# A change to a kernel

A Trainium2 kernel in Tile for eight cores. Each change is traced through the code before it is run; then its result is given, and at the end why.

## The inputs

From the reference program:

~~~python
D_MODEL = 1024
BATCH = 1
SEQ = 1024
DEPTH = 1
N_MEM = 256
ML_HEADS = 4
ML_DIM = 1024
ML_HEAD_DIM = ML_DIM // ML_HEADS
ML_CHUNK = 128
HG_EXPAND = 128
HG_DIM = 1024
HG_HEADS = HG_DIM // HG_EXPAND
HG_VDIM = HG_DIM // HG_HEADS
HG_CHUNK = 64
X_HEADS = 4
X_HEAD_DIM = D_MODEL // X_HEADS
D_FF = 2816
CONV_W = 3
EPS = 1e-6
IN_SPLITS = (2 * ML_DIM, ML_DIM, ML_DIM, 4 * ML_HEADS,
             HG_DIM, HG_DIM, HG_DIM, HG_DIM, HG_DIM,
             D_MODEL, D_MODEL)
IN_DIM = 4 * ML_DIM + 4 * ML_HEADS + 5 * HG_DIM + 2 * D_MODEL
kernel_name = "hybrid_mlstm_hgrn2_gated_merge_encoder"
_drawn_inputs = setup_float32
def setup_float32(seed: int = 0) -> dict:
    key = jax.random.key(0)
    ks = jax.random.split(key, 26)
    f32 = jnp.float32
    def nrm(k, shape, scale):
        return jax.random.normal(k, shape, f32) * scale
    def gain(k, shape):
        return 1.0 + 0.02 * jax.random.normal(k, shape, f32)
    fbias_mask = jnp.array([0.0, 1.0, 0.0, 1.0], f32)[:, None]
    ml_gate_b = (fbias_mask * jnp.linspace(3.0, 6.0, ML_HEADS, dtype=f32)[None, :])[None] \
        + nrm(ks[6], (DEPTH, 4, ML_HEADS), 0.1)
    return {
        "x": nrm(ks[0], (BATCH, SEQ, D_MODEL), 1.0),
        "mem": nrm(ks[1], (BATCH, N_MEM, D_MODEL), 1.0),
        "norm_mix_g": gain(ks[2], (DEPTH, D_MODEL)),
        "w_in": nrm(ks[3], (DEPTH, D_MODEL, IN_DIM), D_MODEL ** -0.5),
        "ml_conv_w": nrm(ks[4], (DEPTH, CONV_W, 2 * ML_DIM), CONV_W ** -0.5),
        "ml_conv_b": nrm(ks[5], (DEPTH, 2 * ML_DIM), 0.02),
        "ml_gate_b": ml_gate_b,
        "ml_norm_g": gain(ks[7], (DEPTH, ML_DIM)),
        "hg_lb": nrm(ks[8], (2, DEPTH + 1, HG_DIM), 0.1),
        "hg_norm_g": gain(ks[9], (DEPTH, HG_DIM)),
        "w_branch_m": nrm(ks[10], (DEPTH, ML_DIM, D_MODEL), ML_DIM ** -0.5),
        "w_branch_h": nrm(ks[11], (DEPTH, HG_DIM, D_MODEL), HG_DIM ** -0.5),
        "w_out": nrm(ks[12], (DEPTH, D_MODEL, D_MODEL), D_MODEL ** -0.5),
        "norm_x_g": gain(ks[13], (DEPTH, D_MODEL)),
        "norm_mem_g": gain(ks[14], (DEPTH, D_MODEL)),
        "w_q_x": nrm(ks[15], (DEPTH, D_MODEL, D_MODEL), D_MODEL ** -0.5),
        "w_kv_x": nrm(ks[16], (DEPTH, D_MODEL, 2 * D_MODEL), D_MODEL ** -0.5),
        "w_o_x": nrm(ks[17], (DEPTH, D_MODEL, D_MODEL), D_MODEL ** -0.5),
        "norm_ffn_g": gain(ks[18], (DEPTH, D_MODEL)),
        "w_up": nrm(ks[19], (DEPTH, D_MODEL, 2 * D_FF), D_MODEL ** -0.5),
        "ffn_conv_w": nrm(ks[20], (DEPTH, CONV_W, D_FF), CONV_W ** -0.5),
        "ffn_conv_b": nrm(ks[21], (DEPTH, D_FF), 0.02),
        "w_down": nrm(ks[22], (DEPTH, D_FF, D_MODEL), D_FF ** -0.5),
        "norm_final_g": gain(ks[23], (D_MODEL,)),
    }
def setup_float32(seed=0):
    import zlib
    import numpy as np
    out = dict(_drawn_inputs(seed))
    spreads = {}
    factors = {'norm_mix_g': 3.933,
     'ml_conv_b': 64.0,
     'ml_norm_g': 21.671,
     'hg_lb': 8.0,
     'hg_norm_g': 8.0,
     'norm_x_g': 8.0,
     'norm_mem_g': 8.0,
     'norm_ffn_g': 14.424,
     'ffn_conv_b': 19.316,
     'norm_final_g': 8.441}
    for name, (base, spread) in spreads.items():
        noise = np.random.default_rng([zlib.crc32(name.encode()), seed]).standard_normal(out[name].shape)
        drawn = base * np.exp(spread * noise) if base else spread * noise
        out[name] = __import__('jax').numpy.asarray(drawn.astype(out[name].dtype))
    for name, factor in factors.items():
        out[name] = (out[name] * factor).astype(out[name].dtype)
    return out
def setup_inputs():
    return {k: jnp.asarray(v).astype(jnp.bfloat16) for k, v in setup_float32(0).items()}
~~~

## The kernel

This version passes the check below. Parts that the changes do not touch are left out, as marked.

~~~python
from concourse import mybir
import concourse.bass as bass
from concourse.masks import make_identity
DEBUG = False
DUMPED = []
F = mybir.dt.float32
B = mybir.dt.bfloat16
H = mybir.dt.float16
I32 = mybir.dt.int32
A = mybir.AluOpType
AF = mybir.ActivationFunctionType
AX = mybir.AxisListType
ALL8 = ("core_a", "core_b", "hbm")
GRP = [list(range(8))]
EPS = 1e-6
NEG = -1.0e30
def input_shard_spec():
    return {
        "ml_norm_g": (None, ("core_a", "core_b")),
        "hg_norm_g": (None, ALL8),
        "hg_lb": (None, None, ALL8),
    }
class K:
    pass
def rsqrt_pool(g, out, v):
    g.nc.gpsimd.tensor_tensor(out, v, g.mhalf[:, 0 : out.shape[1]], A.pow)
def setup_consts(g):
    nc, cp = g.nc, g.cp
    g.idb = cp.tile([128, 128], B, name="idb")
    make_identity(nc, g.idb[:])
    g.idh = cp.tile([128, 128], H, name="idh")
    make_identity(nc, g.idh[:])
    g.idf = cp.tile([128, 128], F, name="idf")
    make_identity(nc, g.idf[:])
    g.mhalf = cp.tile([128, 16], F, name="mhalf")
    nc.vector.memset(g.mhalf[:], -0.5)
    g.onesf = cp.tile([128, 128], F, name="onesf")
    nc.vector.memset(g.onesf[:], 1.0)
    g.le = cp.tile([128, 128], F, name="le")
    g.ge = cp.tile([128, 128], F, name="ge")
    nc.gpsimd.affine_select(out=g.le[:], in_=g.onesf[:], pattern=[[1, 128]], compare_op=A.is_ge, fill=0.0, base=0, channel_multiplier=-1)
    nc.gpsimd.affine_select(out=g.ge[:], in_=g.onesf[:], pattern=[[-1, 128]], compare_op=A.is_ge, fill=0.0, base=0, channel_multiplier=1)
    g.zrow = cp.tile([1, 1], F, name="zrow")
    nc.vector.memset(g.zrow[:], 0.0)
    off = g.vpar * 64
    g.esel = cp.tile([128, 64], F, name="esel")
    nc.vector.tensor_copy(g.esel[:], g.idf[:, bass.ds(off, 64)])
    g.mown = []
    for d, m in ((0, g.le), (1, g.ge)):
        t = cp.tile([128, 64], F, name=f"mown{d}")
        nc.vector.tensor_scalar(t[:], m[:, bass.ds(off, 64)], -NEG, NEG, A.mult, A.add)
        g.mown.append(t)
def load_params(g, part):
    nc, cp, ins = g.nc, g.cp, g.ins
    v = lambda n: ins[n].rearrange("a (r c) -> (a r) c", c=128)
    if part == 0:
        rowa = cp.tile([8, 128], B, name="rowa")
        nc.sync.dma_start(out=rowa[:], in_=v("norm_mix_g"))
        pb = ps_tile(g)[:].bitcast(B)[:, 0:8]
        nc.tensor.transpose(pb, rowa[:], g.idb[0:8, 0:8])
        t = cp.tile([128, 8], F, name="gmix")
        nc.vector.tensor_copy(t[:], pb)
        g.ng = {"mix": t}
        return
    rows = cp.tile([64, 128], B, name="rows")
    lb4 = ins["hg_lb"].rearrange("a b c -> (a b) c")
    nc.sync.dma_start(out=rows[0:4], in_=lb4)
    nc.sync.dma_start(out=rows[4:6], in_=v("ml_norm_g"))
    hd2 = g.shd * 2
    cw = ins["ml_conv_w"].rearrange("a j (r c) -> (a r) j c", c=128)
    for i in range(2):
        for j in range(3):
            nc.sync.dma_start(out=rows[6 + 8 * i + 2 * j : 8 + 8 * i + 2 * j], in_=cw[bass.ds(hd2 + 8 * i, 2), j])
        nc.sync.dma_start(out=rows[12 + 8 * i : 14 + 8 * i], in_=v("ml_conv_b")[bass.ds(hd2 + 8 * i, 2)])
    for i, n in enumerate(("norm_mem_g", "norm_x_g", "norm_ffn_g")):
        nc.sync.dma_start(out=rows[22 + 8 * i : 30 + 8 * i], in_=v(n))
    g.gb = cp.tile([128, 16], B, name="gb")
    nc.sync.dma_start(out=g.gb[:], in_=ins["ml_gate_b"].rearrange("a g h -> a (g h)").to_broadcast([128, 16]))
    g.hgn = cp.tile([128, 128], B, name="hgn")
    nc.sync.dma_start(out=g.hgn[:], in_=ins["hg_norm_g"][:, :].to_broadcast([128, 128]))
    g.rows = rows
def make_params(g):
    nc, cp, rows = g.nc, g.cp, g.rows
    pb = ps_tile(g, "g")[:].bitcast(B)[:, 0:46]
    nc.tensor.transpose(pb, rows[0:46], g.idb[0:46, 0:46])
    g.prm = cp.tile([128, 46], F, name="prm")
    nc.vector.tensor_copy(g.prm[:], pb)
    p = g.prm
    g.lb = cp.tile([128, 2], F, name="lb")
    dlt = cp.tile([128, 2], F, name="dlt")
    lbv = p[:, 0:4].rearrange("p (a b) -> p a b", b=2)
    nc.vector.tensor_tensor(dlt[:], lbv[:, :, 0], lbv[:, :, 1], A.subtract)
    nc.scalar.activation(g.lb[:], dlt[:], AF.Sigmoid)
    g.olb = cp.tile([128, 2], F, name="olb")
    nc.vector.tensor_scalar(g.olb[:], g.lb[:], -1.0, 1.0, A.mult, A.add)
    g.nolb = cp.tile([128, 2], F, name="nolb")
    nc.vector.tensor_scalar(g.nolb[:], g.lb[:], 1.0, -1.0, A.mult, A.add)
    g.ng.update({"mem": p[:, 22:30], "x": p[:, 30:38], "ffn": p[:, 38:46]})
def norm_transpose(g, tiles, dst, gain, n_tok, pool, jt=("t2k", 2), xt=("xh", 8), ptag="ps"):
    nc = g.nc
    n = len(tiles)
    ss = pool.tile([128, n], F, tag="nss", bufs=4, name="nss")
    rs = pool.tile([128, n], F, tag="nrs", bufs=4, name="nrs")
    xn = []
    for i, t in enumerate(tiles):
        jk = pool.tile([128, 1024], B, tag=jt[0], bufs=jt[1], name=jt[0])
        if i % 2 == 0:
            nc.scalar.activation(jk[:], t, AF.Square, accum_out=ss[:, i : i + 1])
        else:
            nc.vector.scalar_tensor_tensor(jk[:], t, 1.0, t, A.mult, A.mult, accum_out=ss[:, i : i + 1])
    nc.vector.tensor_scalar(ss[:], ss[:], 1.0 / 1024, EPS, A.mult, A.add)
    rsqrt_pool(g, rs[:], ss[:])
    for i, t in enumerate(tiles):
        xh = pool.tile([128, 1024], H, tag=xt[0], bufs=xt[1], name=xt[0])
        nc.vector.tensor_scalar(xh[:], t, rs[:, i : i + 1], None, A.mult)
        xn.append(xh)
    for k in range(8):
        pt = ps_tile(g, ptag)
        pb = pt[:].bitcast(H)
        for i, t in enumerate(xn):
            nc.tensor.transpose(pb[:, i * 128 : (i + 1) * 128], t[:, k * 128 : (k + 1) * 128], g.idh[:])
        if k % 2 == 0:
            nc.vector.tensor_scalar(dst(k), pb[:, 0 : n * 128], gain[:, k : k + 1], None, A.mult)
        else:
            nc.scalar.activation(dst(k), pb[:, 0 : n * 128], AF.Copy, scale=gain[:, k : k + 1])
def ps_tile(g, tag="ps"):
    return g.pp.tile([128, 512], F, tag=tag, bufs=g.psb[tag], name=tag)
def proj_T(g, w, c0, rhs_of, n):
    pt = ps_tile(g)
    for k in range(8):
        g.nc.tensor.matmul(pt[:, 0:n], w[:, k, c0 : c0 + 128], rhs_of(k), start=k == 0, stop=k == 7)
    return pt
def dump(g, name, ap):
    if not DEBUG:
        return
    DUMPED.append("dbg_" + name)
    t = g.nc.dram_tensor("dbg_" + name, list(ap.shape), ap.dtype)
    g.nc.sync.dma_start(out=t[:], in_=ap)
def kernel(tc, ins, outs):
    nc = tc.nc
    g = K()
    g.nc, g.tc, g.ins, g.outs = nc, tc, ins, outs
    g.spid = nc.sync.partition_id()
    g.vpid = nc.vector.partition_id()
    g.shd = g.spid // 2
    g.vhd = g.vpid // 2
    g.vpar = g.vpid % 2
    g.gpar = nc.gpsimd.partition_id() % 2
    with tc.sbuf_pool(name="cp", bufs=1) as cp, tc.sbuf_pool(name="wp", bufs=1) as wp:
        g.cp, g.wp = cp, wp
        g.kvr = cp.tile([128, 8, 512], H, name="kvr")
        g.rg = cp.tile([128, 8, 256], H, name="rg")
        g.ry = cp.tile([128, 8, 256], H, name="ry")
        g.W = {}
        g.w2cm = None
        phase1(g)
        phase2(g)
        g.w2cm.__exit__(None, None, None)
def phase1(g):
    nc, tc, ins = g.nc, g.tc, g.ins
    with tc.psum_pool(name="pp1", bufs=6) as pp, tc.sbuf_pool(name="p1", bufs=1) as p1:
        g.pp, g.p1 = pp, p1
        g.psb = {"ps": 3, "h": 2, "g": 1}
        z_cm = tc.sbuf_pool(name="zp", bufs=1, side="right")
        zp = z_cm.__enter__()
        g.zp = zp
        x_cm = tc.sbuf_pool(name="xp", bufs=1)
        xp = x_cm.__enter__()
        g.xp = xp
        xt = []
        for i in range(4):
            t = xp.tile([128, 2, 1024], B, tag="xt", bufs=4, name="xt")
            nc.sync.dma_start(out=t[:], in_=ins["x"][0, i * 256 : (i + 1) * 256, :].rearrange("(b p) c -> p b c", p=128))
            xt += [t[:, 0], t[:, 1]]
        setup_consts(g)
        load_params(g, 0)
        win = ins["w_in"][0].rearrange("(k p) c -> p k c", p=128)
        c128 = g.spid * 128
        h256 = g.shd * 256
        def wload(src, tag, bufs, w):
            t = zp.tile([128, 8, w], B, tag=tag, bufs=bufs, name=tag)
            o = 0
            for s, n in src:
                nc.sync.dma_start(out=t[:, :, o : o + n], in_=s)
                o += n
            return t
        wff = wload([(win[:, :, bass.ds(c128 + 5136, 128)], 128)], "w2", 3, 128)
        wfb = wload([(win[:, :, bass.ds(c128 + 6160, 128)], 128)], "w2", 3, 128)
        wg = wload([(win[:, :, 4096:4112], 16)], "wg", 1, 16)
        whq = wload([(win[:, :, bass.ds(c128 + 4112, 128)], 128)], "w2", 3, 128)
        load_params(g, 1)
        wig = wload([(win[:, :, bass.ds(c128 + 7184, 128)], 128), (win[:, :, bass.ds(c128 + 8208, 128)], 128)], "w4", 4, 256)
        wk = wload([(win[:, :, bass.ds(h256 + 1024, 256)], 256)], "w4", 4, 256)
        wv = wload([(win[:, :, bass.ds(h256 + 2048, 256)], 256)], "w4", 4, 256)
        wgt = wload([(win[:, :, bass.ds(c128 + 9232, 128)], 128), (win[:, :, bass.ds(c128 + 10256, 128)], 128)], "w4", 4, 256)
        wq = wload([(win[:, :, bass.ds(h256, 256)], 256)], "w4", 4, 256)
        wo = wload([(win[:, :, bass.ds(h256 + 3072, 256)], 256)], "w4", 4, 256)
        mt = xp.tile([128, 2, 1024], B, name="mt")
        nc.sync.dma_start(out=mt[:], in_=ins["mem"][0].rearrange("(b p) c -> p b c", p=128))
        wkvs = ins["w_kv_x"][0].rearrange("(k p) c -> p k c", p=128)
        wkv = wload([(wkvs[:, :, bass.ds(c128, 128)], 128), (wkvs[:, :, bass.ds(c128 + 1024, 128)], 128)], "w4", 4, 256)
        load_w(g, "w_branch_m", g.wp)
        t_cm = tc.sbuf_pool(name="tp", bufs=1, side="right")
        tp = t_cm.__enter__()
        g.tp = tp
        z = zp.tile([128, 8, 1096], H, name="z")
        nc.gpsimd.memset(z[:, :, 0:1], 0.0)
        nc.gpsimd.memset(z[:, :, 1025:1096], 0.0)
        sig = [tp.tile([128, 1024], F, tag="sig", bufs=3, name="sig") for _ in range(2)]
        for hh in range(2):
            norm_transpose(g, xt[hh * 4 : hh * 4 + 4], lambda k: z[:, k, 1 + hh * 512 : 513 + hh * 512], g.ng["mix"], 512, xp)
            for s, w in zip(sig, (wff, wfb)):
                pt = proj_T(g, w, 0, lambda k: z[:, k, 1 + hh * 512 : 513 + hh * 512], 512)
                nc.scalar.activation(s[:, hh * 512 : hh * 512 + 512], pt[:], AF.Sigmoid)
        dump(g, "z", z[:])
        make_params(g)
        mn = zp.tile([128, 8, 256], H, name="mn")
        norm_transpose(g, [mt[:, 0], mt[:, 1]], lambda k: mn[:, k, :], g.ng["mem"], 256, xp, ptag="g")
        x_cm.__exit__(None, None, None)
        off = g.gpar * 64
        zq = zp.tile([128, 8, 8, 66], H, name="zq")
        for k in range(8):
            src = z[:, k, bass.ds(off, 1024)].rearrange("p (s t) -> p s t", t=128)[:, :, 0:66]
            nc.gpsimd.tensor_copy(zq[:, k], src)
        gp = ps_tile(g)
        for b in range(8):
            for k in range(8):
                nc.tensor.matmul(gp[:, b * 16 : b * 16 + 16], z[:, k, 1 + b * 128 : 129 + b * 128], wg[:, k, :], start=k == 0, stop=k == 7)
        g4 = p1.tile([128, 8, 4], F, name="g4")
        gpv = gp[:, 0:128].rearrange("p (b q h) -> p b q h", b=8, q=4)
        gbv = g.gb[:].rearrange("p (q h) -> p q h", q=4)
        nc.vector.tensor_tensor(g4[:], gpv[:, :, :, bass.ds(g.vhd, 1)].rearrange("p b q h -> p b (q h)"), gbv[:, :, bass.ds(g.vhd, 1)].rearrange("p q h -> p (q h)").unsqueeze(1).to_broadcast([128, 8, 4]), A.add)
        xg = g4[:].rearrange("p b (d q) -> p q d b", q=2)
        ax = p1.tile([128, 2, 8], F, name="ax")
        nc.vector.scalar_tensor_tensor(ax[:], xg[:, 1], -1.0, xg[:, 1], A.mult, A.max)
        sg = p1.tile([128, 2, 8], F, name="sg")
        nc.scalar.activation(sg[:], ax[:], AF.Sigmoid)
        lsg = p1.tile([128, 2, 8], F, name="lsg")
        nc.scalar.activation(lsg[:], sg[:], AF.Ln)
        lf = p1.tile([128, 2, 8], F, name="lf")
        nc.vector.scalar_tensor_tensor(lf[:], xg[:, 1], 0.0, lsg[:], A.min, A.add)
        Pf, kh = [], []
        for d in range(2):
            s = sig[d]
            kk = p1.tile([128, 1024], H, name=f"kh{d}")
            nc.vector.tensor_scalar(kk[:], s[:], g.nolb[:, d : d + 1], g.olb[:, d : d + 1], A.mult, A.add)
            nc.scalar.activation(s[:], s[:], AF.Ln, bias=g.lb[:, d : d + 1], scale=g.olb[:, d : d + 1])
            P = p1.tile([128, 1025], F, name=f"P{d}")
# ... lines 249 to 252 left out
        qh = p1.tile([128, 1024], H, name="qh")
        for hh in range(2):
            pt = proj_T(g, whq, 0, lambda k: z[:, k, 1 + hh * 512 : 513 + hh * 512], 512)
            th = tp.tile([128, 512], H, tag="th", bufs=3, name="th")
            nc.scalar.activation(th[:], pt[:], AF.Tanh, scale=0.5)
            nc.vector.scalar_tensor_tensor(qh[:, hh * 512 : hh * 512 + 512], th[:], 1.0, pt[:], A.add, A.mult)
        vh = p1.tile([128, 8, 128], H, name="vh")
        gg = p1.tile([128, 8, 128], H, name="gg")
        for b2 in range(4):
# ... lines 262 to 267 left out
            th = tp.tile([128, 2, 128], H, tag="th", bufs=3, name="th")
            nc.scalar.activation(th[:], pv[:, :, 128:256], AF.Tanh, scale=0.5)
            nc.vector.scalar_tensor_tensor(gg[:, 2 * b2 : 2 * b2 + 2], th[:], 1.0, pv[:, :, 128:256], A.add, A.mult)
        nc.gpsimd.tensor_tensor(gg[:], gg[:], g.hgn[:].unsqueeze(1).to_broadcast([128, 8, 128]), A.mult)
        ysend = p1.tile([128, 8, 256], H, name="ysend")
        ml_gates(g, g4, lf)
        h_cm = tc.sbuf_pool(name="hgp", bufs=2, reuse_waits="tile")
        hp = h_cm.__enter__()
        hg = hgrn(g, hp, Pf, kh, qh, vh, gg, ysend)
        next(hg)
        ml_proj(g, z, zq, wk, wq, wv, "k")
        next(hg)
        ml_proj(g, z, zq, wk, wq, wv, "v")
        gsend = tp.tile([128, 8, 256], H, tag="sig", bufs=3, name="sig")
        for gi in range(2):
            for hh in range(2):
                pt = proj_T(g, wgt, gi * 128, lambda k: z[:, k, 1 + hh * 512 : 513 + hh * 512], 512)
                th = tp.tile([128, 4, 128], H, tag="th", bufs=3, name="th")
                nc.scalar.activation(th[:], pt[:].rearrange("p (s t) -> p s t", t=128), AF.Tanh, scale=0.5)
                nc.vector.tensor_scalar(gsend[:, hh * 4 : hh * 4 + 4, gi * 128 : gi * 128 + 128], th[:], 0.5, 0.5, A.mult, A.add)
        with tc.collective(replica_groups=GRP, shared_outs=[g.rg[:]], sems=1) as cc:
            (s,) = cc.sems
            inc = cc.remote_dma_broadcast_einops(g.rg[:], gsend[:], remote_sem=s, rearrange="R p S f -> S p R f")
            cc.wait_inc(s, inc, acquire=[g.rg[:]])
        next(hg)
        ml_proj(g, z, zq, wk, wq, wv, "q")
        og = p1.tile([128, 2, 512], H, name="og")
        for ct in range(2):
            pt = proj_T(g, wo, ct * 128, lambda k: zq[:, k, :, 1:65], 512)
            th = tp.tile([128, 512], H, tag="th", bufs=3, name="th")
            nc.scalar.activation(th[:], pt[:], AF.Tanh, scale=0.5)
            nc.vector.tensor_scalar(og[:, ct], th[:], 1.0, g.prm[:, 4 + ct : 5 + ct], A.add, A.mult)
        next(hg)
        kv_proj(g, mn, wkv)
        for _ in hg:
            pass
        h_cm.__exit__(None, None, None)
        t_cm.__exit__(None, None, None)
        z_cm.__exit__(None, None, None)
        g.w2cm = tc.sbuf_pool(name="w2p", bufs=5, side="right", reuse_waits="tile")
        g.w2p = g.w2cm.__enter__()
# ... lines 309 to 312 left out
        with tc.collective(replica_groups=GRP, shared_outs=[g.ry[:]], sems=1) as cc:
            (s,) = cc.sems
            inc = cc.remote_dma_broadcast_einops(g.ry[:], ysend[:], remote_sem=s, rearrange="R p S f -> S p R f")
            cc.wait_inc(s, inc, acquire=[g.ry[:]])
        up = ins["w_up"][0].rearrange("(k p) c -> p k c", p=128)
        for n in ("w_o_x", "up0"):
            t = g.w2p.tile([128, 8, 1024], B, tag="v", name="v")
            nc.gpsimd.tensor_copy(t[0:1, 0, 0:1], g.ry[0:1, 0, 0:1])
            src = up[:, :, 2816:3840] if n == "up0" else ins[n][0].rearrange("(k p) c -> p k c", p=128)
            nc.sync.dma_start(out=t[:], in_=src)
            g.W[n] = t
        g.UP0 = g.W["up0"]
# ... lines 325 to 327 left out
def load_w(g, name, pool, sl=None, tag="w"):
    t = pool.tile([128, 8, 1024], B, tag=tag, name=tag)
    src = g.ins[name][0].rearrange("(k p) c -> p k c", p=128)
    if sl is not None:
        src = sl(src)
    kk, cc = src.shape[1], src.shape[2]
    g.nc.sync.dma_start(out=t[:, 0:kk, 0:cc], in_=src)
    g.W[name] = t
    return t
def ml_proj(g, z, zq, wk, wq, wv, part):
    nc, p1 = g.nc, g.p1
    prm = g.prm
    def taps(shp):
        return [g.tp.tile(shp, H, tag="t2h", bufs=8, name="t2h") for _ in range(3)]
    def silu2(y, dst):
        nc.vector.tensor_tensor(y[1][:], y[1][:], y[0][:], A.add)
        nc.vector.tensor_tensor(y[1][:], y[1][:], y[2][:], A.add)
        nc.scalar.activation(y[0][:], y[1][:], AF.Tanh, scale=0.5)
        nc.vector.tensor_scalar(y[0][:], y[0][:], 1.0, None, A.add)
        nc.vector.tensor_tensor(dst, y[0][:], y[1][:], A.mult)
    if part == "k":
        g.kT = p1.tile([128, 2, 1024], H, name="kT")
        for ct in range(2):
            y = taps([128, 1024])
            c = lambda j: prm[:, 14 + 2 * j + ct : 15 + 2 * j + ct]
            nc.vector.memset(y[0][:, 0:1], 0.0)
            nc.vector.memset(y[2][:, 1023:1024], 0.0)
            for hh in range(2):
                pt = proj_T(g, wk, ct * 128, lambda k: z[:, k, 1 + hh * 512 : 513 + hh * 512], 512)
                o = hh * 512
                nc.scalar.activation(y[1][:, o : o + 512], pt[:], AF.Identity, scale=c(1), bias=prm[:, 20 + ct : 21 + ct])
                n = 512 - hh
                nc.scalar.activation(y[0][:, o + 1 : o + 1 + n], pt[:, 0:n], AF.Copy, scale=c(0))
                f = 1 - hh
                nc.scalar.activation(y[2][:, o - 1 + f : o + 511], pt[:, f:512], AF.Copy, scale=c(2))
            silu2(y, g.kT[:, ct, :])
    elif part == "q":
        g.qT = p1.tile([128, 2, 512], H, name="qT")
        for ct in range(2):
            y = taps([128, 8, 64])
            c = lambda j: prm[:, 6 + 2 * j + ct : 7 + 2 * j + ct]
            for hh in range(2):
                pt = proj_T(g, wq, ct * 128, lambda k: zq[:, k, hh * 4 : hh * 4 + 4, :], 264)
                pv = pt[:, 0:264].rearrange("p (s t) -> p s t", t=66)
                hs = slice(hh * 4, hh * 4 + 4)
                nc.scalar.activation(y[1][:, hs, :], pv[:, :, 1:65], AF.Identity, scale=c(1), bias=prm[:, 12 + ct : 13 + ct])
                nc.scalar.activation(y[0][:, hs, :], pv[:, :, 0:64], AF.Copy, scale=c(0))
                nc.scalar.activation(y[2][:, hs, :], pv[:, :, 2:66], AF.Copy, scale=c(2))
            silu2(y, g.qT[:, ct, :].rearrange("p (s t) -> p s t", t=64))
    else:
        g.vx = p1.tile([128, 8, 260], H, name="vx")
        nc.gpsimd.memset(g.vx[:, :, 256:257], 1.0)
        for b2 in range(4):
            pt = ps_tile(g)
            for b in (2 * b2, 2 * b2 + 1):
                for k in range(8):
                    nc.tensor.matmul(pt[:, (b % 2) * 256 : (b % 2) * 256 + 256], z[:, k, 1 + b * 128 : 129 + b * 128], wv[:, k, :], start=k == 0, stop=k == 7)
            nc.scalar.copy(g.vx[:, 2 * b2 : 2 * b2 + 2, 0:256], pt[:].rearrange("p (b x) -> p b x", b=2))
def hgrn(g, hp, Pf, kh, qh, vh, gg, ysend):
    nc = g.nc
    C80 = 80.0
    o_ps = [g.pp.tile([128, 4, 128], F, tag="o", bufs=2, name="o") for _ in range(2)]
    Kt = [hp.tile([128, 8, 4, 64], B, tag=f"Kt{d}", bufs=1, name=f"Kt{d}") for d in range(2)]
    att = [hp.tile([128, 8, 128], B, tag=f"att{d}", bufs=1, name=f"att{d}") for d in range(2)]
    dec = []
    for d in range(2):
        nc.gpsimd.memset(Kt[d][:], 0.0)
        nc.gpsimd.memset(att[d][:], 0.0)
        pv = Pf[d][:, 0:1024].rearrange("p (c t) -> p c t", t=128)[:, :, 0]
        pn = Pf[d][:, 1:1025].rearrange("p (c t) -> p c t", t=128)[:, :, 127]
        dd = hp.tile([128, 8], F, tag=f"dec{d}", bufs=1, name=f"dec{d}")
# ... lines 399 to 403 left out
    for step, (d, hf) in enumerate(((0, 0), (1, 1), (0, 1), (1, 0))):
        P = Pf[d]
        eng = nc.vector if step < 2 else nc.gpsimd
        t0 = hf * 512
        so = 1 - d
# ... lines 409 to 417 left out
        def arg(ref, nblk, blk, eng):
            a = hp.tile([128, 512], F, tag="arg", bufs=3, name="arg")
            eng.tensor_tensor(a[:].rearrange("p (c t) -> p c t", t=blk), seq.rearrange("p (c t) -> p c t", t=blk), ref.unsqueeze(2).to_broadcast([128, nblk, blk]), A.subtract)
            return a
        def ex(src, scale, shp):
            e = hp.tile(shp, B, tag="ex", bufs=3, name="ex")
            nc.scalar.activation(e[:], src, AF.Exp, scale=scale)
            return e
        a = arg(r16, 32, 16, eng)
        nc.vector.tensor_scalar(a[:], a[:], C80, -C80, A.min, A.max)
        e = ex(a[:], sgn, [128, 512])
        Qt = hp.tile([128, 512], B, tag="Qt", name="Qt")
        nc.vector.tensor_tensor(Qt[:], e[:], q, A.mult)
        ak = hp.tile([128, 8, 160], F, tag="ak", bufs=1, name="ak")
# ... lines 432 to 445 left out
        ek = hp.tile([128, 8, 160], B, tag="ek", bufs=1, name="ek")
        nc.scalar.activation(ek[:], ak[:], AF.Exp, scale=-sgn)
        k4 = kk.rearrange("p (c t) -> p c t", t=64)
        for i, (o, n, lo, hi) in enumerate(segs):
            nc.vector.tensor_tensor(Kt[d][:, :, i, lo:hi], ek[:, :, o : o + n], k4[:, :, lo:hi], A.mult)
        a = arg(pr, 4, 128, nc.gpsimd)
        av = a[:].rearrange("p (c h t) -> p c h t", h=2, t=64)
        qv = q.rearrange("p (c h t) -> p c h t", h=2, t=64)
# ... lines 454 to 456 left out
        Kx = hp.tile([128, 4, 64], B, tag="Kx", name="Kx")
        nc.vector.tensor_tensor(Kx[:], e[:], kv[:, :, kh_], A.mult)
        e = ex(av[:, :, qh_], sgn, [128, 4, 64])
        Qx = hp.tile([128, 4, 64], B, tag="Qx", name="Qx")
        nc.vector.tensor_tensor(Qx[:], e[:], qv[:, :, qh_], A.mult)
        a0 = arg(p0, 4, 128, nc.gpsimd)
        a1 = arg(pe, 4, 128, nc.gpsimd)
        eq = ex(a0[:] if d == 0 else a1[:], sgn, [128, 512])
        Qc = hp.tile([128, 512], B, tag="Qc", name="Qc")
        nc.vector.tensor_tensor(Qc[:], eq[:], q, A.mult)
        ed = ex(a1[:] if d == 0 else a0[:], -sgn, [128, 512])
        Kd = hp.tile([128, 512], B, tag="Kd", name="Kd")
        nc.vector.tensor_tensor(Kd[:], ed[:], kk, A.mult)
        pt = ps_tile(g, "h")
# ... lines 471 to 478 left out
        msk = (g.le if d == 0 else g.ge)[:].bitcast(I32).rearrange("p (h t) -> p h t", h=2)
        for hh in range(2):
            ps_ = slice(hh * 64, hh * 64 + 64)
            nc.vector.copy_predicated(ad[ps_, :, hh], msk[ps_, hh].unsqueeze(1).to_broadcast([64, 4, 64]), pv[ps_, :, hh])
        ps_ = slice(kh_ * 64, kh_ * 64 + 64)
        nc.scalar.copy(ad[ps_, :, qh_], pv[ps_, :, qh_])
        pt = ps_tile(g, "h")
        pb = pt[:].bitcast(B)
        for c in range(4):
            nc.tensor.transpose(pb[:, c * 128 : c * 128 + 128], Kd[:, c * 128 : c * 128 + 128], g.idb[:])
        kdn = hp.tile([128, 4, 128], B, tag="kdn", name="kdn")
        nc.scalar.copy(kdn[:], pb[:, 0:512].rearrange("p (c t) -> p c t", t=128))
        up = ps_tile(g, "h")
        for c in range(4):
            nc.tensor.matmul(up[:, c * 128 : c * 128 + 128], kdn[:, c, :], vh[:, hf * 4 + c, :], start=True, stop=True)
        order = range(4) if d == 0 else range(3, -1, -1)
        for c in order:
# ... lines 496 to 502 left out
            if has_state:
                Sb = hp.tile([128, 128], B, tag=f"Sb{d}", bufs=3, name=f"Sb{d}")
                nc.scalar.copy(Sb[:], S32[d][:])
                nc.tensor.matmul(ot, Qc[:, c * 128 : c * 128 + 128], Sb[:], start=False, stop=last and c == order[3])
            Sn = hp.tile([128, 128], F, tag=f"S{d}", bufs=3, name=f"S{d}")
# ... lines 508 to 513 left out
    for hf in range(2):
        ss = hp.tile([128, 4], F, tag="hss", name="hss")
        for c in range(4):
            jk = hp.tile([128, 128], B, tag="hjk", name="hjk")
            nc.scalar.activation(jk[:], o_ps[hf][:, c, :], AF.Square, accum_out=ss[:, c : c + 1])
        nc.vector.tensor_scalar(ss[:], ss[:], 1.0 / 32, 16 * EPS, A.mult, A.add)
        rs = hp.tile([128, 4], F, tag="hrs", name="hrs")
        rsqrt_pool(g, rs[:], ss[:])
        y = hp.tile([128, 4, 128], H, tag="hy", name="hy")
        pt = ps_tile(g, "h")
        pb = pt[:].bitcast(H)
        for c in range(4):
            nc.vector.scalar_tensor_tensor(y[:, c, :], o_ps[hf][:, c, :], rs[:, c : c + 1], gg[:, hf * 4 + c, :], A.mult, A.mult)
            nc.tensor.transpose(pb[:, c * 128 : c * 128 + 128], y[:, c, :], g.idh[:])
        nc.vector.tensor_copy(ysend[:, hf * 4 : hf * 4 + 4, 128:256], pb[:, 0:512].rearrange("p (c t) -> p c t", t=128))
def ml_gates(g, g4, lf):
    nc = g.nc
    mp = g.p1
    off = g.vpar * 64
    g.acol, g.mbc, g.ad = [], [], []
    g.emo = mp.tile([128, 8], F, name="emo")
    for d in range(2):
        tri = g.le if d == 0 else g.ge
        pt = ps_tile(g, "g")
        nc.tensor.matmul(pt[:, 0:8], tri[:], lf[:, d, :], start=True, stop=True)
        nc.tensor.matmul(pt[:, 8:16], g.onesf[:], lf[:, d, :], start=True, stop=True)
        tot = mp.tile([128, 8], F, name=f"tot{d}")
        nc.vector.tensor_copy(tot[:], pt[:, 8:16])
        inc = mp.tile([128, 8], F, name=f"inc{d}")
        rv = (lambda t: t[:, :]) if d == 0 else (lambda t: t[:, ::-1])
        nc.vector.tensor_tensor_scan(rv(inc), g.onesf[:, 0:8], rv(tot), 0.0, A.mult, A.add)
        nc.vector.tensor_tensor(inc[:], inc[:], tot[:], A.subtract)
        Bn = mp.tile([128, 8], F, name=f"Bn{d}")
        nc.vector.tensor_tensor(Bn[:], inc[:], pt[:, 0:8], A.add)
        a = mp.tile([128, 8], F, name=f"acol{d}")
        nc.vector.tensor_tensor(a[:], g4[:, :, 2 * d], Bn[:], A.subtract)
        g.acol.append(a)
        Mr = g.tp.tile([1, 1024], F, tag="sig", bufs=3, name="sig")
        rows = g.tp.tile([1, 1024], F, tag="sig", bufs=3, name="sig")
        for hh in range(2):
            pr = ps_tile(g, "g")
            for b in range(4):
                nc.tensor.matmul(pr[0:1, b * 128 : b * 128 + 128], a[:, hh * 4 + b : hh * 4 + b + 1], g.idf[:], start=True, stop=True)
            nc.scalar.copy(rows[:, hh * 512 : hh * 512 + 512], pr[0:1, :])
        z1 = g.zrow[:].to_broadcast([1, 1024])
        nc.vector.tensor_tensor_scan(rv(Mr), rv(rows), z1, 0.0, A.max, A.max)
        Mo = g.tp.tile([1, 8, 64], F, tag="sig", bufs=3, name="sig")
        nc.vector.tensor_copy(Mo[:], Mr[:].rearrange("p (s t) -> p s t", t=128)[:, :, bass.ds(off, 64)])
        pm = ps_tile(g, "g")
        nc.tensor.matmul(pm[:], g.onesf[0:1, :], Mo[:].rearrange("p s t -> p (s t)"), start=True, stop=True)
        mb = mp.tile([128, 512], F, name=f"mbc{d}")
# ... lines 565 to 569 left out
        em = mp.tile([128, 8], F, name=f"em{d}")
# ... lines 571 to 578 left out
        ad = mp.tile([128, 8, 64], F, name=f"ad{d}")
        nc.gpsimd.tensor_tensor(ad[:], a[:].unsqueeze(2).to_broadcast([128, 8, 64]), mb[:].rearrange("p (j t) -> p j t", t=64), A.subtract)
        nc.gpsimd.tensor_tensor(ad[:], ad[:], g.mown[d][:].unsqueeze(1).to_broadcast([128, 8, 64]), A.add)
        g.ad.append(ad)
    dump(g, "acol0", g.acol[0][:])
# ... lines 584 to 586 left out
def kv_proj(g, mn, wkv):
    nc, tc = g.nc, g.tc
    kvs = g.tp.tile([128, 512], H, tag="th", bufs=3, name="th")
    pt = proj_T(g, wkv, 0, lambda k: mn[:, k, :], 256)
    for m in range(2):
        for k in range(8):
            nc.tensor.matmul(pt[:, 256 + m * 128 : 384 + m * 128], mn[:, k, m * 128 : m * 128 + 128], wkv[:, k, 128:256], start=k == 0, stop=k == 7)
    nc.scalar.copy(kvs[:], pt[:])
    with tc.collective(replica_groups=GRP, shared_outs=[g.kvr[:]], sems=1) as cc:
        (s,) = cc.sems
        inc = cc.remote_dma_broadcast_einops(g.kvr[:], kvs[:], remote_sem=s, repeat="R p f -> S p R f")
        cc.wait_inc(s, inc, acquire=[g.kvr[:]])
def ml_attn(g, mp, og, ysend):
    nc = g.nc
    SC = 1.0 / 64
    Ps = []
    for d in range(2):
        D = mp.tile([128, 4608], B, name=f"D{d}")
        Dv = D[:, 0:4096].rearrange("p (j t) -> p j t", t=512)
        Dd = D[:].rearrange("p (j x) -> p j x", x=576)[:, :, 0:64]
        for j in range(8):
            if d == 0 and j % 2 == 1:
                nc.gpsimd.memset(Dv[:, j, (j - 1) * 64 : j * 64], 0.0)
            if d == 1 and j % 2 == 0:
                nc.gpsimd.memset(Dv[:, j, (j + 1) * 64 : (j + 2) * 64], 0.0)
        nc.scalar.activation(Dd, g.ad[d][:], AF.Exp)
        Ps.append(Dv)
    jf = list(range(8))
    for j in jf:
        sp = ps_tile(g)
        for ct in range(2):
            nc.tensor.matmul(sp[:], g.kT[:, ct, j * 128 : j * 128 + 128], g.qT[:, ct, :], start=ct == 0, stop=ct == 1)
        if j < 7:
            nc.scalar.activation(Ps[0][:, j, (j + 1) * 64 : 512], g.mbc[0][:, (j + 1) * 64 : 512], AF.Exp, bias=g.acol[0][:, j : j + 1], scale=-1.0)
# ... lines 621 to 624 left out
    ym = mp.tile([128, 4, 256], H, name="ym")
    num = [[None] * 4, [None] * 4]
    for d, tag in ((0, "o"), (1, "h")):
        for pair in range(2) if d == 0 else (1, 0):
            pt = g.pp.tile([128, 512], F, tag=tag, bufs=2, name=tag)
# ... lines 630 to 632 left out
    h1 = mp.tile([128, 4, 256], F, name="h1")
# ... lines 634 to 641 left out
    for t0 in (2, 0):
        rr = mp.tile([128, 4], F, tag="rr", bufs=2, name="rr")
# ... lines 644 to 647 left out
        ss = mp.tile([128, 2], F, tag="mss", bufs=2, name="mss")
        for i in range(2):
            t = t0 + i
            h0 = mp.tile([128, 256], F, tag="h0", bufs=4, name="h0")
# ... lines 652 to 655 left out
        rs = mp.tile([128, 2], F, tag="mrs", bufs=2, name="mrs")
        rsqrt_pool(g, rs[:], ss[:])
        pb = ps_tile(g)[:].bitcast(H)
        for i in range(2):
            t = t0 + i
            nc.vector.tensor_scalar(ym[:, t, :], h1[:, t], rs[:, i : i + 1], None, A.mult)
            for ct in range(2):
                nc.tensor.transpose(pb[:, ct * 256 + i * 128 : ct * 256 + i * 128 + 128], ym[:, t, ct * 128 : ct * 128 + 128], g.idh[:])
        for ct in range(2):
            dst = ysend[:, 2 * t0 : 2 * t0 + 4, ct * 64 : ct * 64 + 64]
            cs = lambda v: v.rearrange("p (s t) -> p s t", t=64)
            nc.vector.tensor_tensor(dst, cs(pb[:, ct * 256 : ct * 256 + 256]), cs(og[:, ct, t0 * 128 : t0 * 128 + 256]), A.mult)
def rms_T(g, x, gain, dst, pool):
    nc = g.nc
    ss = pool.tile([128, 1], F, tag="rss", bufs=2, name="rss")
    jk = pool.tile([128, 1024], B, tag="rjk", bufs=1, name="rjk")
    nc.scalar.activation(jk[:], x[:], AF.Square, accum_out=ss[:])
    nc.vector.tensor_scalar(ss[:], ss[:], 1.0 / 1024, EPS, A.mult, A.add)
    rs = pool.tile([128, 1], F, tag="rrs", bufs=2, name="rrs")
    rsqrt_pool(g, rs[:], ss[:])
    xn = pool.tile([128, 1024], H, tag="rxn", bufs=1, name="rxn")
    nc.vector.tensor_scalar(xn[:], x[:], rs[:], None, A.mult)
    for h in range(2):
        pt = ps_tile(g)
        pb = pt[:].bitcast(H)
        for k in range(4):
            nc.tensor.transpose(pb[:, k * 128 : k * 128 + 128], xn[:, (h * 4 + k) * 128 : (h * 4 + k + 1) * 128], g.idh[:])
        nc.vector.tensor_tensor(dst(h), pb[:, 0:512].rearrange("p (k t) -> p k t", t=128), gain[:, h * 4 : h * 4 + 4].unsqueeze(2).to_broadcast([128, 4, 128]), A.mult)
def phase2(g):
    nc, tc, ins = g.nc, g.tc, g.ins
    w2p = g.w2p
    with tc.psum_pool(name="pp2", bufs=6, reuse_waits="tile") as pp, tc.sbuf_pool(name="w3p", bufs=2, reuse_waits="tile") as w3p, tc.sbuf_pool(name="p2", bufs=1, reuse_waits="tile") as p2:
        g.pp = pp
        g.psb = {"ps": 6}
        W = g.W
        g.xo = p2.tile([128, 1024], B, name="xo")
        nc.sync.dma_start(out=g.xo[:], in_=ins["x"][0, bass.ds(g.spid * 128, 128), :])
        up = ins["w_up"][0].rearrange("(k p) c -> p k c", p=128)
        dn = ins["w_down"][0].rearrange("(k p) c -> p k c", p=128)
        UP, DN = [g.UP0], []
        for c0, n, pl, tg in ((3840, 1024, w3p, "u"), (4864, 768, w3p, "u"), (0, 1024, g.wp, "w"), (1024, 1024, w2p, "v"), (2048, 768, w2p, "v")):
            t = pl.tile([128, 8, 1024], B, tag=tg, name=tg)
            if pl is w3p:
                nc.gpsimd.tensor_copy(t[0:1, 0, 0:1], g.ry[0:1, 0, 0:1])
            nc.sync.dma_start(out=t[:, :, 0:n], in_=up[:, :, c0 : c0 + n])
            UP.append(t)
        for k0, n in ((0, 8), (8, 8), (16, 6)):
            t = w2p.tile([128, 8, 1024], B, tag="v", name="v")
            nc.sync.dma_start(out=t[:, 0:n, :], in_=dn[:, k0 : k0 + n, :])
            DN.append(t)
        frow = p2.tile([88, 128], B, name="frow")
        for j in range(3):
            nc.sync.dma_start(out=frow[22 * j : 22 * j + 22], in_=ins["ffn_conv_w"][:, j].rearrange("a (r c) -> (a r) c", c=128))
        nc.sync.dma_start(out=frow[66:88], in_=ins["ffn_conv_b"].rearrange("a (r c) -> (a r) c", c=128))
        fng = p2.tile([128, 1024], B, name="fng")
        nc.sync.dma_start(out=fng[:], in_=ins["norm_final_g"][:].unsqueeze(0).to_broadcast([128, 1024]))
        pt = ps_tile(g)
        pb = pt[:].bitcast(B)[:, 0:88]
        nc.tensor.transpose(pb, frow[:], g.idb[0:88, 0:88])
        fp = p2.tile([128, 88], F, name="fp")
        nc.vector.tensor_copy(fp[:], pb)
        mg = p2.tile([128, 8, 128], H, name="mg")
        for og in range(2):
            pm = ps_tile(g)
            ph = ps_tile(g)
            for o in range(4):
                oc = og * 4 + o
                for kt in range(8):
                    h, ct = kt // 2, kt % 2
                    nc.tensor.matmul(pm[:, o * 128 : o * 128 + 128], W["w_branch_m"][:, kt, oc * 128 : oc * 128 + 128], g.ry[:, 2 * h : 2 * h + 2, ct * 64 : ct * 64 + 64], start=kt == 0, stop=kt == 7)
                for kt in range(8):
                    nc.tensor.matmul(ph[:, o * 128 : o * 128 + 128], W["w_branch_h"][:, kt, oc * 128 : oc * 128 + 128], g.ry[:, kt, 128:256], start=kt == 0, stop=kt == 7)
            t0 = p2.tile([128, 4, 128], F, tag="mt", bufs=2, name="mt")
            t1 = p2.tile([128, 4, 128], F, tag="mt", bufs=2, name="mt")
# ... lines 730 to 732 left out
        def dense_res(lhsT_of, nk, w_of, res, dst):
            for h in range(2):
                pt = ps_tile(g)
                for k in range(nk):
                    nc.tensor.matmul(pt[:], lhsT_of(k), w_of(k)[:, h * 512 : h * 512 + 512], start=k == 0, stop=k == nk - 1)
                nc.vector.tensor_tensor(dst[:, h * 512 : h * 512 + 512], pt[:], res[:, h * 512 : h * 512 + 512], A.add)
        x1 = p2.tile([128, 1024], F, name="x1")
        dense_res(lambda k: mg[:, k, :], 8, lambda k: W["w_out"][:, k, :], g.xo, x1)
        dump(g, "x1", x1[:])
        uT = p2.tile([128, 8, 128], H, name="uT")
        rms_T(g, x1, g.ng["x"], lambda h: uT[:, h * 4 : h * 4 + 4, :], p2)
        qx = p2.tile([128, 8, 128], H, name="qx")
        for og in range(2):
# ... lines 746 to 751 left out
        mx = p2.tile([128, 4], F, name="mx")
        sm = p2.tile([128, 4], F, name="sm")
        pr = p2.tile([128, 4, 256], B, name="pr")
# ... lines 755 to 766 left out
        pT = p2.tile([128, 8, 128], B, name="pT")
        for hp_ in range(2):
            pt = ps_tile(g)
            pb = pt[:].bitcast(B)
            for i in range(4):
                hx, m = 2 * hp_ + i // 2, i % 2
                nc.tensor.transpose(pb[:, i * 128 : i * 128 + 128], pr[:, hx, m * 128 : m * 128 + 128], g.idb[:])
            nc.vector.tensor_copy(pT[:, hp_ * 4 : hp_ * 4 + 4, :], pb[:, 0:512].rearrange("p (k t) -> p k t", t=128))
        aT = p2.tile([128, 8, 128], B, name="aT")
        for og in range(2):
            pt = ps_tile(g)
            for o in range(4):
                ct = og * 4 + o
                hx = ct // 2
                for m in range(2):
                    nc.tensor.matmul(pt[:, o * 128 : o * 128 + 128], g.kvr[:, ct, 256 + m * 128 : 384 + m * 128], pT[:, hx * 2 + m, :], start=m == 0, stop=m == 1)
            nc.scalar.copy(aT[:, og * 4 : og * 4 + 4, :], pt[:].rearrange("p (o t) -> p o t", t=128))
        x2 = p2.tile([128, 1024], F, name="x2")
        dense_res(lambda k: aT[:, k, :], 8, lambda k: W["w_o_x"][:, k, :], x1, x2)
        dump(g, "x2", x2[:])
        vT = p2.tile([128, 8, 130], H, name="vT")
        rms_T(g, x2, g.ng["ffn"], lambda h: vT[:, h * 4 : h * 4 + 4, 1:129], p2)
        es = p2.tile([128, 8, 2], H, name="es")
        nc.vector.tensor_copy(es[:, :, 0:1], vT[:, :, 1:2])
        nc.vector.tensor_copy(es[:, :, 1:2], vT[:, :, 128:129])
        er = p2.tile([128, 10, 16], H, name="er")
        nc.gpsimd.memset(er[:, 0:1, :], 0.0)
        nc.gpsimd.memset(er[:, 9:10, :], 0.0)
        with tc.collective(replica_groups=GRP, shared_outs=[er[:, 1:9, :]], sems=1) as cc:
            (s,) = cc.sems
            inc = cc.remote_dma_broadcast_einops(er[:, 1:9, :], es[:].rearrange("p a b -> p (a b)"), remote_sem=s, repeat="R p f -> S p R f")
            cc.wait_inc(s, inc, acquire=[er[:, 1:9, :]])
        erv = er[:].rearrange("p r (k e) -> p r k e", e=2)
        nc.vector.tensor_copy(vT[:, :, 0:1], erv[:, bass.ds(g.vpid, 1), :, 1].rearrange("p r k -> p k r"))
        nc.vector.tensor_copy(vT[:, :, 129:130], erv[:, bass.ds(g.vpid + 2, 1), :, 0].rearrange("p r k -> p k r"))
        bT = p2.tile([128, 22, 128], B, name="bT")
        for b4 in range(6):
# ... lines 804 to 811 left out
        hT = p2.tile([128, 22, 128], B, name="hT")
        for a3 in range(8):
            pt = ps_tile(g)
            n = min(3, 22 - a3 * 3)
            cv = p2.tile([128, 3, 128], F, tag="cv", bufs=3, name="cv")
            ge = p2.tile([128, 3, 128], B, tag="ge", bufs=3, name="ge")
# ... lines 818 to 822 left out
            for i in range(n):
                ti = a3 * 3 + i
                ap = pt[:, i * 130 : i * 130 + 130]
                nc.scalar.activation(cv[:, i, :], ap[:, 1:129], AF.Copy, scale=fp[:, 22 + ti : 23 + ti])
                nc.vector.scalar_tensor_tensor(cv[:, i, :], ap[:, 0:128], fp[:, ti : ti + 1], cv[:, i, :], A.mult, A.add)
                nc.vector.scalar_tensor_tensor(cv[:, i, :], ap[:, 2:130], fp[:, 44 + ti : 45 + ti], cv[:, i, :], A.mult, A.add)
                nc.scalar.activation(ge[:, i, :], cv[:, i, :], AF.Gelu_apprx_tanh, bias=fp[:, 66 + ti : 67 + ti])
            nc.vector.tensor_tensor(hT[:, a3 * 3 : a3 * 3 + n, :], ge[:, 0:n, :], bT[:, a3 * 3 : a3 * 3 + n, :], A.mult)
        x3 = p2.tile([128, 1024], F, name="x3")
        pts = [g.pp.tile([128, 512], F, tag="o", bufs=2, name="o") for _ in range(2)]
# ... lines 833 to 837 left out
        ss = p2.tile([128, 1], F, name="fss")
        jk = p2.tile([128, 1024], B, tag="rjk", bufs=1, name="rjk")
        nc.scalar.activation(jk[:], x3[:], AF.Square, accum_out=ss[:])
        nc.vector.tensor_scalar(ss[:], ss[:], 1.0 / 1024, EPS, A.mult, A.add)
        rs = p2.tile([128, 1], F, name="frs")
        rsqrt_pool(g, rs[:], ss[:])
        yo = p2.tile([128, 1024], B, tag="rjk", bufs=1, name="rjk")
        nc.vector.scalar_tensor_tensor(yo[:], x3[:], rs[:], fng[:], A.mult, A.mult)
        of = w3p.tile([128, 8, 1024], B, tag="u", name="u")
        with tc.collective(replica_groups=GRP, shared_outs=[of[:]], sems=1) as cc:
            (s,) = cc.sems
            inc = cc.remote_dma_broadcast_einops(of[:], yo[:], remote_sem=s, repeat="R p f -> S p R f")
            cc.wait_inc(s, inc, acquire=[of[:]])
        nc.sync.dma_start(out=g.outs[0][0].rearrange("(r p) f -> p r f", p=128), in_=of[:])
~~~

## The check

Each version is built for the chip and then run in the instruction-level simulator with its race detector on. The run must end, and the outputs must be finite and agree with the reference within bounds. A version can fail by a data race, a semaphore race, a deadlock, NaN or inf, wrong values, a read of memory that it has not written, or a refusal by the build. The simulator fills memory that was never written with NaN and refuses most reads of bytes that still belong to an earlier tile. Tile gives a tile its slot at its first write; tiles of one tag take their slots in the order in which the code first writes them, while other ready work may be reordered; a deadlock over slots is found when the kernel is built.

## Change 1, to the kernel above

~~~diff
--- before.py
+++ after.py
@@ -79,12 +79,20 @@
     g.hgn = cp.tile([128, 128], B, name="hgn")
     nc.sync.dma_start(out=g.hgn[:], in_=ins["hg_norm_g"][:, :].to_broadcast([128, 128]))
     g.rows = rows
+    g.frow = cp.tile([88, 128], B, name="frow")
+    for j in range(3):
+        nc.sync.dma_start(out=g.frow[22 * j : 22 * j + 22], in_=ins["ffn_conv_w"][:, j].rearrange("a (r c) -> (a r) c", c=128))
+    nc.sync.dma_start(out=g.frow[66:88], in_=ins["ffn_conv_b"].rearrange("a (r c) -> (a r) c", c=128))
 def make_params(g):
     nc, cp, rows = g.nc, g.cp, g.rows
     pb = ps_tile(g, "g")[:].bitcast(B)[:, 0:46]
     nc.tensor.transpose(pb, rows[0:46], g.idb[0:46, 0:46])
     g.prm = cp.tile([128, 46], F, name="prm")
     nc.vector.tensor_copy(g.prm[:], pb)
+    pb = ps_tile(g, "g")[:].bitcast(B)[:, 0:88]
+    nc.tensor.transpose(pb, g.frow[:], g.idb[0:88, 0:88])
+    g.fp = cp.tile([128, 88], F, name="fp")
+    nc.vector.tensor_copy(g.fp[:], pb)
     p = g.prm
     g.lb = cp.tile([128, 2], F, name="lb")
     dlt = cp.tile([128, 2], F, name="dlt")
@@ -703,17 +711,9 @@
             t = w2p.tile([128, 8, 1024], B, tag="v", name="v")
             nc.sync.dma_start(out=t[:, 0:n, :], in_=dn[:, k0 : k0 + n, :])
             DN.append(t)
-        frow = p2.tile([88, 128], B, name="frow")
-        for j in range(3):
-            nc.sync.dma_start(out=frow[22 * j : 22 * j + 22], in_=ins["ffn_conv_w"][:, j].rearrange("a (r c) -> (a r) c", c=128))
-        nc.sync.dma_start(out=frow[66:88], in_=ins["ffn_conv_b"].rearrange("a (r c) -> (a r) c", c=128))
         fng = p2.tile([128, 1024], B, name="fng")
         nc.sync.dma_start(out=fng[:], in_=ins["norm_final_g"][:].unsqueeze(0).to_broadcast([128, 1024]))
-        pt = ps_tile(g)
-        pb = pt[:].bitcast(B)[:, 0:88]
-        nc.tensor.transpose(pb, frow[:], g.idb[0:88, 0:88])
-        fp = p2.tile([128, 88], F, name="fp")
-        nc.vector.tensor_copy(fp[:], pb)
+        fp = g.fp
         mg = p2.tile([128, 8, 128], H, name="mg")
         for og in range(2):
             pm = ps_tile(g)
~~~

### Trace

1. The hunks, in diff order.
- Hunk 1, `load_params` part 1: new tile `g.frow`, [88,128] bf16 in pool `cp`, with four loads on the sync queue, three from `ffn_conv_w` and one from `ffn_conv_b`.
- Hunk 2, `make_params`: a second `ps_tile(g, "g")` (tag "g", one bank), a TensorE transpose of `g.frow`, a new `cp` tile `g.fp` [128,88] fp32, and a VectorE copy from PSUM.
- Hunk 3, `phase2`: `frow`, `fp`, their loads, the `ps` tile and the transpose leave `p2`; `fp = g.fp`.

2. Rows of `g.frow`. For j=0, 1, 2 the loads write 0:22, 22:44 and 44:66, and the last writes 66:88. D_FF is 2816 = 22·128, so `"a (r c) -> (a r) c"` gives [22,128] each time. All 88 rows are written before the transpose reads `g.frow[:]`. Tile tracks the DMA writes and makes TensorE wait for them.

3. Operands of the transpose. In is [88,128] bf16, the identity is `g.idb[0:88, 0:88]` bf16, and out is [128,88] bf16 in a bitcast bank: 176 of 2048 bytes. The count is even and the start is aligned, so paired 2-byte writes land where they belong. `nc.vector.tensor_copy(g.fp[:], pb)` reads bf16 from PSUM and writes fp32 to SBUF; the Trainium skill's PSUM page allows VectorE reads of any dtype there. `g.idb` is written in `setup_consts`, before `load_params(g, 0)`.

4. Does the second "g" tile deadlock with one buffer? The first `pb` has two accessors, the transpose and the copy into `g.prm`. The second tile's first write comes after both in program order and waits for that copy. The copy needs nothing from the second tile, so there is no cycle. The next user is `norm_transpose(..., ptag="g")`, which waits for the `g.fp` copy. That copy needs `frow` loads issued early on sync. Banks: 3+2+1 for ps, h, g and 2 for "o" make 8, unchanged.

5. Is the sync queue blocked earlier? The four loads sit after the `hgn` load and before `wig`. They wait on no earlier tile, as `frow` has its own slot. Later w4 loads wait on slots as they did.

6. Phase 2 reads. `fp[:, 22 + ti : 23 + ti]`, `fp[:, ti : ti + 1]`, `fp[:, 44 + ti : 45 + ti]` and `fp[:, 66 + ti : 67 + ti]` with ti from 0 to 21 reach column 87 at most. The layout matches the removed one. `cp` stays open through `phase2(g)`, so the data survives. The removed block takes with it one `ps` rotation and its waits; nothing else used `frow`.

7. Space. `cp` is live throughout phase 1, where the pools are fullest; is there room for 256 + 352 = 608 more bytes per partition? Each slot is rounded up to 32 bytes.
- `cp` before: kvr, rg and ry 8192+4096+4096 = 16384; constants idb 256, idh 256, idf 512, mhalf 64, onesf 512, le 512, ge 512, zrow 32, esel 256, mown 512 = 3424; rowa 256, gmix 32, rows 256, gb 32, hgn 256 = 832; prm 192 and four 32s = 320. Total 20960.
- `wp`: one slot "w" of 8·1024·2 = 16384.
- `p1`: g4, ax, sg, lsg, lf 384; kh 4096; P 2·4128 = 8256; qh, vh, gg 6144; ysend 4096; og 2048; kT 4096; qT 2048; vx 4160; emo 32; per direction in `ml_gates` five of 32 plus mbc 2048 plus ad 2048 = 4256, twice 8512. Total 43872.
- `zp` (right): w2 6144, wg 256, w4 16384, z 17536, mn 4096, zq 8448 = 52864.
- `tp` (right): sig 12288, th 3072, t2h 16384 = 31744.

8. The remaining pool is the larger of `xp` and `hgp`, since `x_cm.__exit__` comes before `h_cm` opens.
- `xp`: xt 16384, mt 4096, t2k 4096, xh 16384, nss and nrs 256 = 41216.
- `hgp` (bufs=2 by default): Kt 8192, att 4096, dec 64, arg 6144, ex 3072, Qt 2048, ak 5120, ek 2560, Kx 1024, Qx 1024, Qc 2048, Kd 2048, kdn 2048, Sb 1536, S 3072, hss and hrs 128, hjk 512, hy 2048 = 46784.

9. Are all six open together? `t_cm` and `z_cm` exit only after `h_cm.__exit__`, and `p1`, `cp` and `wp` enclose them. So yes, while `hgrn` runs. Before the change: 20960 + 16384 + 43872 + 52864 + 31744 + 46784 = 212608.
The usable limit from the SBUF page of the Trainium skill is 224 KiB less 16 KiB of descriptor scratch, about 208 KiB (at most 212992). The passing kernel has 384 bytes left on the printed tiles, and left-out lines can only take from that.

10. After the change: `g.frow` is 128·2 = 256, `g.fp` is 88·4 = 352, both multiples of 32. The total is 212608 + 608 = 213216, which is 224 over 212992. Without the rounding the excess would nearly vanish: the printed slots give back about 250 bytes, leaving the sum a few tens of bytes under. The padding to 32 bytes per partition is stated for Tile's SBUF tiles, so the rounded sum stands.

11. Does the space freed in `p2` help? `p2` opens only in `phase2`, after `hgp`, `tp` and `zp` are closed. There `cp` grows by 608 and `p2` shrinks by 608, a wash. Phase 1 gets nothing back.

12. Weighing. Dataflow, PSUM slots, operand rules and indices of the move all close. The one failure found is the space of phase 1: two tiles moved into the pool that lives under the tightest point overrun it by 224 bytes, and this would be met at the build, before any instruction runs. The uncertainty is whether the allocator's limit is exactly 208 KiB. The forecast is a refusal by the build for lack of SBUF space.

Verdict before the run: the build refuses it (chance of passing: 13 in 100).

### Result

The version was refused by the build.

~~~text
ValueError: Not enough space for pool "hgp" with 45.6875 kb per partition, max_allocated=0 in MemoryType.SB. There was 45.3125 kb per partition left
Pool allocated at kernel.py:325
~~~

## Trying a fix

Steps 7 to 10 found it: `hgp` needs 45.6875 kb (46784 bytes, step 8's sum), 45.3125 kb are left, so 384 are missing. Both `g.frow` and `rowa` are dead before `x_cm.__exit__`; moving their 512 bytes from `cp` to `xp` suffices, whereas `g.frow` alone frees 256.

~~~diff
--- before.py
+++ after.py
@@ -55,5 +55,5 @@
     v = lambda n: ins[n].rearrange("a (r c) -> (a r) c", c=128)
     if part == 0:
-        rowa = cp.tile([8, 128], B, name="rowa")
+        rowa = g.xp.tile([8, 128], B, name="rowa")
         nc.sync.dma_start(out=rowa[:], in_=v("norm_mix_g"))
         pb = ps_tile(g)[:].bitcast(B)[:, 0:8]
@@ -80,5 +80,5 @@
     nc.sync.dma_start(out=g.hgn[:], in_=ins["hg_norm_g"][:, :].to_broadcast([128, 128]))
     g.rows = rows
-    g.frow = cp.tile([88, 128], B, name="frow")
+    g.frow = g.xp.tile([88, 128], B, name="frow")
     for j in range(3):
         nc.sync.dma_start(out=g.frow[22 * j : 22 * j + 22], in_=ins["ffn_conv_w"][:, j].rearrange("a (r c) -> (a r) c", c=128))
~~~

With 512 bytes out of `cp`, 46912 are left for `hgp`, 128 more than it needs. `xp` grows to 41728, still below `hgp`. Both tiles are read for the last time by transposes issued before `xp` closes, and Tile orders the reuse. In phase 2 `cp` is 96 above the original while `p2` is 608 below. The risk is the pool in the left-out lines before the `ry` collective, which likely has room for 96 bytes. Chance of passing: 93 in 100.

The patched version passed the check.

The pass confirms that taking `rowa` and `g.frow` out of `cp` lets `hgp` fit, and that no second fault was hidden behind the refusal; nothing ran on a chip. The patch cures the shortage and keeps the change: only the pool of two short-lived tiles differs, and no order is given up. `rows`, last read in `make_params`, could have moved instead of `rowa`. The forecast guessed at a left-out pool; the pass shows that it has room.

## Why change 1 failed

A pool must fit in what the pools still open leave. The rule comes from the message. Before the change 47008 bytes, the message's 46400 plus the 608 that the diff adds to `cp`, would have been free for `hgp`, 224 more than it needs; that margin alone protected the passing kernel.

On a chip. The build refuses this version, so no program exists and nothing reaches a chip.

The trace in hindsight. The forecast of a refusal was right, and steps 7 to 10 decided it.

Step 12 is false in "overrun it by 224 bytes": the shortfall is 384. Step 9's sum of the printed tiles recounts to 212608, but its 384 bytes left before the change were an upper bound; the message implies 224. Against a limit of 212992 that is a difference of 160 bytes. It lies likely in left-out lines, or the limit is not exactly 208 KiB; the message does not say which.

The doubt about the limit did not change the outcome. The refused build did not test the dataflow and PSUM findings of steps 2 to 6. The patched version passed with the same transposes, copies and indices, which bears them out for the check.

To carry over. When a tile moves from a late pool into one that stays open for the whole kernel, add up every pool open at the fullest moment, in padded bytes. Space freed in a pool that opens later does not offset the growth. Where that sum is too large, a tile whose last reader comes early can go into a pool that closes before that moment, if that pool has room for it.
